# A change to a kernel

A Trainium2 kernel in raw Bass. Each change is traced through the code before it is run; then its result is given, and at the end why.

## The inputs

From the reference program:

~~~python
D_MODEL = 1024
BATCH = 1
SEQ = 512
DEPTH = 1
CHUNK = 64
Q_BLOCK = 128
NORM_EPS = 1e-5
POOL_WIDTH = D_MODEL // 2
POOL_WINDOWS = (2, 4, 8, 16)
POOL_GROUPS = len(POOL_WINDOWS)
POOL_GROUP_DIM = POOL_WIDTH // POOL_GROUPS
DIFF_HEADS = 4
DIFF_HEAD_DIM = 64
DIFF_V_DIM = 2 * DIFF_HEAD_DIM
DIFF_WIDTH = DIFF_HEADS * DIFF_V_DIM
QK_WIDTH = DIFF_HEADS * 2 * DIFF_HEAD_DIM
MIX_WIDTH = POOL_WIDTH + DIFF_WIDTH
IN_WIDTH = POOL_WIDTH + 2 * QK_WIDTH + DIFF_WIDTH
ROT_DIM = DIFF_HEAD_DIM // 4
ROPE_THETA = 500000.0
MEM_LEN = 256
X_HEADS = 4
X_HEAD_DIM = D_MODEL // X_HEADS
N_EXPERTS = 32
TOP_K = 4
D_EXPERT = D_MODEL
SWIGLU_ALPHA = 1.702
SWIGLU_LIMIT = 7.0
EXPERT_BLOCK = 128
HEAD_DIM = 64
RWKV_HEADS = 12
RWKV_WIDTH = RWKV_HEADS * HEAD_DIM
DECAY_LORA = 64
ICLR_LORA = 64
GATE_LORA = 128
ATTN_GROUPS = ((128, 1), (512, 4), (2048, 16))
HEADS_PER_GROUP = 4
ATTN_HEADS = HEADS_PER_GROUP * len(ATTN_GROUPS)
ATTN_WIDTH = ATTN_HEADS * HEAD_DIM
ATTN_BLOCK = 128
def setup_inputs(seed=0):
    out = dict(first_inputs(seed))
    for name, value in second_inputs(seed + 1).items():
        if name != "x":
            out[name + "_2"] = value
    return out
def setup_inputs(seed=0):
    import zlib
    import numpy as np
    out = dict(_drawn_inputs(seed))
    spreads = {}
    factors = {'lambda_k2': 5.774,
     'xattn_norm_g': 8.0,
     'mem_norm_g': 6.171,
     'b_gu': 32.221,
     'b_down': 35.615,
     'g_post_mix_2': 3.784,
     'w2_2': 8.0,
     'lnx_w_2': 4.282,
     'lnx_b_2': 8.0,
     'g_pre_ffn_2': 2.891,
     'g_post_ffn_2': 3.934,
     'ffn_norm_g': 4.378,
     'b_router': 6.622}
    for name, (base, spread) in spreads.items():
        noise = np.random.default_rng([zlib.crc32(name.encode()), seed]).standard_normal(out[name].shape)
        drawn = base * np.exp(spread * noise) if base else spread * noise
        out[name] = __import__('jax').numpy.asarray(drawn.astype(out[name].dtype))
    for name, factor in factors.items():
        out[name] = (out[name] * factor).astype(out[name].dtype)
    return out
~~~

## The kernel

This version passes the check below. Parts that the changes do not touch are left out, as marked.

~~~python
import math
from contextlib import ExitStack, nullcontext
import concourse.bass as bass
from concourse import mybir
from concourse.alu_op_type import AluOpType as ALU
F32 = mybir.dt.float32
F32R = mybir.dt.float32r
BF16 = mybir.dt.bfloat16
I32 = mybir.dt.int32
U32 = mybir.dt.uint32
ACT = mybir.ActivationFunctionType
AX = mybir.AxisListType
P = 128
D = 1024
KD = D // P
S = 512
NT = S // P
MEM = 256
MT = MEM // P
# ... lines 20 to 22 left out
DH = 4
HD = 64
# ... lines 25 to 30 left out
RW = 768
RT = RW // P
# ... lines 33 to 38 left out
UC = 256
# ... lines 40 to 89 left out
class Machine:
    def __init__(self, nc, ctx, dram, units):
        self.nc, self.dram, self.ctx = nc, dram, ctx
        self.ring = Ring(nc, ctx, units)
        self.psum = ctx.enter_context(nc.psum_tensor("psum", [P, 8, 512], F32))
        self.ps = [self.psum[:, i, :] for i in range(8)]
        self.X = ctx.enter_context(nc.sbuf_tensor("X", [P, NT, D], F32))
        self.cols = ctx.enter_context(nc.sbuf_tensor("cols", [P, NCOLS], F32))
        self.ident = ctx.enter_context(nc.sbuf_tensor("ident", [P, P], F32))
# ... lines 99 to 106 left out
    def sem(self, name):
        return self.ctx.enter_context(self.nc.semaphore(name))
# ... lines 109 to 113 left out
    def col(self, name, i=0, n=1):
        o, _ = COLS[name]
        return self.cols[:, o + i:o + i + n]
# ... lines 117 to 119 left out
    def row(self, name, part=P):
# ... lines 121 to 124 left out
        self.sem, self.base = m.named(name)
        self.m, self.name = m, name
    def at(self, n):
        return self.base + n
    def end(self, n):
        self.m.counts[self.name] = self.base + n
def stage_signals(m, *names):
    return [Signal(m, n) for n in names]
def start(m):
    nc = m.nc
    loaded = Signal(m, "loaded")
# ... lines 136 to 140 left out
            sp.dma_start(m.ident[:, :], m.const("ident")).then_inc(loaded.sem, 16)
# ... lines 142 to 144 left out
def norm(m, st, src, nt, eps, xn, width=D, row=None, gate=None, dst=None, parts=None, scale=None, shift=None,
         spill=None, out=None, split=None):
    nc, ps = m.nc, m.ps
    tmp = st.enter_context(nc.sbuf_tensor(m.name("norm_stats"), [P, 4, nt], F32))
    squares, mean, root, scaled, turned, loaded, rowed, stored, whole, rounded = stage_signals(
# ... lines 150 to 155 left out
    turns = dst is not None or parts is not None
    with nc.Block() as block:
# ... lines 158 to 161 left out
        def _(act):
            if row is not None:
                act.dma_start(rowb[:, :], row).then_inc(loaded.sem, 16)
            for t in range(nt):
                sink = xn if xn is not src else m.psum[:, 2 * t:2 * t + 2, :].rearrange("p a b -> p (a b)")
                sink = sink[:, t, :] if xn is not src else sink
                nc.scalar.activation(sink, src[:, t, :], ACT.Square,
                                     accum_out=tmp[:, 0, t:t + 1]).then_inc(squares.sem, 1)
# ... lines 170 to 288 left out
    def end(self, n):
        self.rounded.end(n), self.ready.end(n)
def split_tile(m, w, x, ktiles, j, bank, n=S):
    c, out = slice(j * P, (j + 1) * P), m.ps[bank][:, 0:n]
    for k in range(ktiles):
        ins = m.nc.tensor.matmul(out, w[0][:, k, c], x[0][:, k, 0:n], start=(k == 0), stop=False)
# ... lines 295 to 297 left out
        ins = m.nc.tensor.matmul(out, w[1][:, k, c], x[0][:, k, 0:n], start=False, stop=(k == ktiles - 1))
# ... lines 299 to 302 left out
def project_first(m, x, split, up, qk, v, y, tabs):
    nc, ps = m.nc, m.ps
    done, freed, loaded, angle, sines, roped, pooled, partner, pool_out, y_rounded = stage_signals(
# ... lines 306 to 312 left out
    with nc.Block() as block:
# ... lines 314 to 374 left out
        def _(dve):
# ... lines 376 to 425 left out
            dve.wait_ge(y_rounded.sem, y_rounded.at(4))
            for g in range(4):
                V.scalar_tensor_tensor(y_low[:, g, :], ps[4 + g][:, :], m.col("pool_scale", g), y_high[:, g, :].bitcast(F32),
# ... lines 429 to 431 left out
    roped.end(8), pool_out.end(4), y_rounded.end(4)
def lambda_column(m, st, neglam):
    nc = m.nc
    rows = st.enter_context(nc.sbuf_tensor("lambda_rows", [P, 2, 2, HD], F32))
    tmp = st.enter_context(nc.sbuf_tensor("lambda_tmp", [P, 8], F32))
    loaded, step, exps = stage_signals(m, "row_loaded", "lambda_step", "lambda_exp")
    with nc.Block() as block:
        @block.sync
        def _(sp):
            sp.dma_start(rows[:, :, :, :].rearrange("p a b d -> p (a b d)"), m.row("lambdas")).then_inc(loaded.sem, 16)
# ... lines 442 to 446 left out
        def _(dve):
            dve.wait_ge(loaded.sem, loaded.at(16))
            nc.vector.tensor_tensor(rows[:, :, 0, :], rows[:, :, 0, :], rows[:, :, 1, :], ALU.mult).then_inc(step.sem, 1)
            dve.wait_ge(step.sem, step.at(1))
            nc.vector.tensor_reduce(tmp[:, 0:2], rows[:, :, 0, :], AX.X, ALU.add).then_inc(step.sem, 1)
            dve.wait_ge(exps.sem, exps.at(1))
            nc.vector.scalar_tensor_tensor(neglam, tmp[:, 3:4], -LAM_INIT, tmp[:, 2:3], ALU.add, ALU.subtract)
    loaded.end(16), step.end(2), exps.end(1)
def diff_attention(m, st, qk, v, neglam, y, mod, split):
    nc, ps = m.nc, m.ps
    N = DH * NT
    sb = lambda name, shape: st.enter_context(nc.sbuf_tensor(name, shape, F32))
# ... lines 459 to 523 stand in the diff
                nc.scalar.activation(y_high[:, 4 + h, :], ps[h][:, :], ACT.Identity, scale=m.subln).then_inc(y_rounded.sem, 1)
        @block.vector
        def _(dve):
            V = nc.vector
            k = [0]
            def step(ins):
# ... lines 530 to 535 stand in the diff
                if i < N:
                    n = i % NT
                    if i >= 2:
                        dve.wait_ge(combined.sem, combined.at(i - 1))
                    for c in range(2):
                        dve.wait_ge(scored.sem, scored.at(2 * i + c + 1))
                        step(V.scalar_tensor_tensor(sc[:, i % 2, c, 0:(n + 1) * P], ps[2 * (i % 2) + c][:, 0:(n + 1) * P],
                                                    HD ** -0.5, mask[:, (3 - n) * P:S], ALU.mult, ALU.add))
                        V.tensor_reduce(stat[:, i, c, 0:1], sc[:, i % 2, c, 0:(n + 1) * P], AX.X, ALU.max,
                                        negate=True).then_inc(maxed.sem, 1)
                if 1 <= i <= N:
                    j = i - 1
                    w = (j % NT + 1) * P
                    dve.wait_ge(expd.sem, expd.at(2 * j + 2))
                    step(V.reciprocal(stat[:, j, :, 2:3], stat[:, j, :, 1:2]))
                    step(V.tensor_scalar(stat[:, j, 1, 3:4], stat[:, j, 1, 2:3], neglam, None, ALU.mult))
                    if j >= 2:
                        dve.wait_ge(turned.sem, turned.at(j - 1))
                    step(V.tensor_scalar(a[:, j % 2, 0:w], sc[:, j % 2, 0, 0:w], stat[:, j, 0, 2:3], None, ALU.mult))
                    V.scalar_tensor_tensor(a[:, j % 2, 0:w], sc[:, j % 2, 1, 0:w], stat[:, j, 1, 3:4], a[:, j % 2, 0:w],
                                           ALU.mult, ALU.add).then_inc(combined.sem, 1)
                if i >= 2:
                    j = i - 2
                    dve.wait_ge(made.sem, made.at(j + 1))
# ... lines 560 to 575 stand in the diff
                dve.wait_ge(y_rounded.sem, y_rounded.at(h + 1))
                V.scalar_tensor_tensor(y_low[:, 4 + h, :], ps[h][:, :], m.subln, y_high[:, 4 + h, :].bitcast(F32),
# ... lines 578 to 584 stand in the diff
    with nc.Block() as block:
        @block.sync
        def _(sp):
            m.ring.load(sp, 4)
            if fetch is not None:
                sp.dma_start(fetch[0][:, :, :], fetch[1].rearrange("(t p) d -> p t d", p=P)).then_inc(fetched.sem, 16)
                sp.wait_ge(fetched.sem, fetched.at(16))
        @block.tensor
        def _(pe):
            for u in range(4):
# ... lines 595 to 605 left out
        def _(dve):
            for i in range(16):
# ... lines 608 to 610 left out
                z = m.X[:, i % 4, i // 4 * UC:(i // 4 + 1) * UC]
                nc.vector.tensor_tensor(z, ps[i % 8][:, 0:UC], z, ALU.add).then_inc(freed.sem, 1)
    split.end(4), done.end(16), freed.end(16), fetched.end(16 if fetch is not None else 0)
def memory_kv(m, x, split, kT, vm, biases):
    nc, ps = m.nc, m.ps
    done, freed = stage_signals(m, "tile_done", "tile_freed")
    with nc.Block() as block:
# ... lines 618 to 635 left out
        def _(act):
            biases.load(act)
            for i in range(16):
# ... lines 639 to 642 left out
                nc.scalar.copy(dst, ps[i % 8][:, 0:UC]).then_inc(freed.sem, 1)
# ... lines 644 to 649 left out
    nc, ps = m.nc, m.ps
# ... lines 651 to 674 left out
def cross_attention(m, st, q, kT, vm, o, split):
    nc, ps = m.nc, m.ps
    N = XH * NT
    scale = XD ** -0.5
    sb = lambda name, shape: st.enter_context(nc.sbuf_tensor(name, shape, F32))
    p, pT, stat = sb("x_probs", [P, 4, MEM]), sb("x_probs_T", [P, 2, MT, S]), sb("x_stats", [P, N, 4])
    o_high, o_low = o
    scored, maxed, expd, combined, turned, turned_out, made, out_copied, vs, biased, o_rounded = stage_signals(
        m, "scored", "maxed", "exponentials", "combined", "turned", "turned_copied", "av_done", "av_copied", "soft_step",
        "exp_bias", "y_rounded")
    with nc.Block() as block:
# ... lines 686 to 718 left out
        def _(act):
            for i in range(N + 2):
                if i < N:
# ... lines 722 to 724 left out
                    nc.scalar.activation(p[:, i % 4, :], ps[i % 4][:, 0:MEM], ACT.Exp, bias=stat[:, i, 1:2], scale=scale,
                                         accum_out=stat[:, i, 2:3]).then_inc(expd.sem, 1)
# ... lines 727 to 762 left out
def route(m, st, hT, gates, slots, members, index, flag, eye):
    nc, ps = m.nc, m.ps
    sb = lambda name, shape, dt=F32: st.enter_context(nc.sbuf_tensor(name, shape, dt))
# ... lines 766 to 772 left out
    loaded, logit, step, exps, ranked, onehot, listed = stage_signals(
        m, "tables_loaded", "logits_done", "route_step", "gate_exp", "ranked", "rank_onehot", "listed")
    with nc.Block() as block:
# ... lines 776 to 779 left out
        def _(pe):
            T = nc.tensor
# ... lines 782 to 805 left out
            act.dma_start(cst[:, 0, :], m.const("before")).then_inc(loaded.sem, 16)
            act.dma_start(cst[:, 1, :], m.const("ones")).then_inc(loaded.sem, 16)
# ... lines 808 to 873 left out
        self.loaded, self.step = stage_signals(m, "biases_loaded", "bias_step")
    def load(self, act):
        m, full, loaded = self.m, self.full, self.loaded
# ... lines 877 to 880 left out
        Q, full, bias, loaded, step = self.m.nc.gpsimd, self.full, self.bias, self.loaded, self.step
# ... lines 882 to 895 left out
def experts(m, st, index, bias, eye, table, hidden):
    nc, ps, ring = m.nc, m.ps, m.ring
    sb = lambda name, shape, dt=F32: st.enter_context(nc.sbuf_tensor(name, shape, dt))
# ... lines 899 to 916 left out
    N = UE + DNN - U0
    slot = lambda n: ring.buf[:, n % NSLOT, :]
    with nc.Block() as block:
# ... lines 920 to 960 left out
        def _(pe):
            T = nc.tensor
# ... lines 963 to 972 left out
            def gate_up(n0, wait):
                for k in range(GUN):
                    wait(n0 + k)
                    for i, (xs, w) in enumerate(parts(x_high[:, k, :], x_low[:, k, :], n0 + k)):
                        for c in range(4):
                            ins = T.matmul(ps[c][:, :], xs, w[:, c * 512:(c + 1) * 512], start=(k == 0 and i == 0), stop=False)
# ... lines 979 to 984 left out
            def down(n0, wait):
                for q in range(DNN):
                    wait(n0 + q)
                    for k in range(2):
                        for i, (xs, w) in enumerate(parts(h_high[:, 2 * q + k, :], h_low[:, 2 * q + k, :], n0 + q)):
                            for c in range(2):
                                ins = T.matmul(ps[4 + c][:, :], xs, w[:, k * D + c * 512:k * D + (c + 1) * 512],
# ... lines 992 to 1139 left out
def moe_exit(m, members, bias, eye, flag, gates, slots, table, table_over, hidden, place, x, scale, shift, rr, Z, split):
    nc, ps = m.nc, m.ps
    R0, R1 = CAP // P, S // P
    N = NT * TOPK
    at = lambda kb, name, shape, dt=F32: place.at(kb, f"exit_{name}", shape, dt)
# ... lines 1145 to 1162 left out
    added, weighed, squares, mean, root, scaled, turned, whole_made, rounded, over_added, diagonal, summed, cleared = stage_signals(
# ... lines 1164 to 1174 left out
    with nc.Block() as block:
# ... lines 1176 to 1219 left out
        def _(pe):
            T = nc.tensor
# ... lines 1222 to 1318 left out
        def _(dve):
# ... lines 1320 to 1324 left out
            with when(dve):
                for r in range(R1 - R0):
                    with dve.Fori(0, E) as e:
                        i = e + r * E
                        V.tensor_tensor(oc[:, :, :], iota[:, :].unsqueeze(1).to_broadcast([P, NT, P]),
                                        members[:, :, bass.ds(e, 1)].to_broadcast([P, NT, P]), ALU.is_equal).then_inc(onehot.sem, 1)
                        V.tensor_scalar(sel[:, :], eye[:, bass.ds(e, 1)].to_broadcast([96, P]), 1.0, None, ALU.mult).then_inc(prep.sem, 1)
                        dve.wait_ge(listed.sem, i + 1)
                        V.tensor_reduce(lf[:, :], ps[6][:, 0:2], AX.X, ALU.add).then_inc(prep.sem, 1)
# ... lines 1334 to 1354 left out
            V.memset(lf[:, :], 0.0).then_inc(cleared.sem, 1)
# ... lines 1356 to 1390 left out
                weigh(t)
                if t > 0:
                    low_parts(t - 1)
            stats(NT - 1)
            low_parts(NT - 1)
    loaded.end(48), diagonal.end(NT), summed.end(NT), cleared.end(1), added.end(3 * NT), weighed.end(NT), squares.end(2 * NT), mean.end(3 * NT), root.end(NT), scaled.end(NT)
    turned.end(2 * NT), whole_made.end(2 * NT), rounded.end(2 * NT)
    for z in landed:
        z.end(16)
class Modulation:
# ... lines 1401 to 1412 stand in the diff
            u = i - 1
# ... lines 1414 to 1434 stand in the diff
        dve.wait_ge(self.turned.sem, self.turned.at(self.UNITS))
        V.tensor_tensor(out.rearrange("p q k -> p (q k)"), m.ps[7][:, UC:UC + 3 * KD], m.col("b_ada", 3 * KD * h, 3 * KD),
                        ALU.add).then_inc(self.step.sem, 1)
        dve.wait_ge(self.step.sem, self.step.at(1))
# ... lines 1439 to 1444 stand in the diff
    with nc.Block() as block:
        @block.sync
        def _(sp):
            m.ring.load(sp, 0)
        @block.tensor
        def _(pe):
            for k in range(KD):
                ins = nc.tensor.matmul(ps[k // 4][:, k % 4 * P:(k % 4 + 1) * P], columns[:, k:k + 1].to_broadcast([P, P]),
                                       m.ident[:, :], start=True, stop=True)
            ins.then_inc(done.sem, 1)
        @block.vector
        def _(dve):
            dve.wait_ge(done.sem, done.at(1))
            nc.vector.tensor_copy(row, m.psum[:, 0:2, :].rearrange("p a b -> p (a b)"))
    done.end(1)
def project_attention(m, st, x, split, qk, v, Z, rr):
    nc, ps = m.nc, m.ps
    sb = lambda name, shape, dt=F32: st.enter_context(nc.sbuf_tensor(name, shape, dt))
    rot, cs, sn, t1, t2 = sb("rot2", [P, P]), sb("cos2", [P, S]), sb("sin2", [P, S]), sb("rot2_a", [P, S]), sb("rot2_b", [P, S])
    done, freed, loaded, step, partner, roped = stage_signals(
        m, "tile_done", "tile_freed", "tables_loaded", "rope_step", "partner_used", "rot_done")
    n_qk, n_v = 2 * RT, 3 * NT
    with nc.Block() as block:
# ... lines 1468 to 1471 left out
        def _(pe):
            def turn(j):
# ... lines 1474 to 1478 left out
                nc.tensor.matmul(ps[4 + j % 4][:, :], rot[:, :], qk[:, j, :], start=True, stop=True).then_inc(roped.sem, 1)
# ... lines 1480 to 1497 left out
        def _(act):
# ... lines 1499 to 1501 left out
            for i in range(n_qk + n_v):
                if i < n_qk and i % 2 == 0:
                    split.round(act, i // 2 + 1)
                elif i >= n_qk and (i - n_qk) % NT == 0 and i + NT < n_qk + n_v:
                    split.round(act, RT + (i - n_qk) // NT + 1)
                act.wait_ge(done.sem, done.at(i + 1))
                if i < n_qk:
                    nc.scalar.copy(qk[:, i, :], ps[i % 4][:, :]).then_inc(freed.sem, 1)
                else:
                    u, t = (i - n_qk) // NT, (i - n_qk) % NT
                    nc.scalar.copy(v[:, t, u * UC:(u + 1) * UC], ps[i % 4][:, 0:UC]).then_inc(freed.sem, 1)
        @block.vector
        def _(dve):
            V = nc.vector
            def rope(j):
                dve.wait_ge(roped.sem, roped.at(j + 1))
                V.tensor_tensor(t1[:, :], qk[:, j, :], cs[:, :], ALU.mult).then_inc(step.sem, 1)
# ... lines 1519 to 1521 left out
                V.tensor_tensor(qk[:, j, :], t1[:, :], t2[:, :], ALU.add).then_inc(step.sem, 1)
# ... lines 1523 to 1537 left out
def dilated_attention(m, st, qk, v, oT, kept, kept_X, mod, split, room):
    nc, ps = m.nc, m.ps
    N = 4 * NT
    sb = lambda name, shape, dt=F32: st.enter_context(nc.sbuf_tensor(name, shape, dt))
    masks = [sb("mask4", [P, S]), sb("mask16", [P, S]), sb("mask_band", [P, 2 * P])]
    (sc, pT), stat = room, sb("dil_stats", [P, N, 4])
    loaded, scored, masked, maxed, expd, combined, turned, turned_out, made, out_copied, vs, stored, X_stored = stage_signals(
        m, "tables_loaded", "scored", "masked", "maxed", "exponentials", "combined", "turned", "turned_copied", "av_done",
        "av_copied", "soft_step", "rows_stored", "X_stored")
    def groups(n):
        b = min(2, n + 1)
        return [(1, 0, n + 1, 0), (2, 0, n + 1, n + 1), (0, n + 1 - b, b, 2 * (n + 1))]
    def blocks(n):
        return [(g, k0 + b) for g, k0, nb, _ in groups(n) for b in range(nb)]
    parts = [(len(blocks(i % NT)) + 3) // 4 for i in range(N)]
    before = [sum(parts[:i]) for i in range(N + 1)]
    with nc.Block() as block:
        @block.sync
        def _(sp):
            sp.dma_start(kept_X, m.X[:, :, :].rearrange("p a b -> p (a b)")).then_inc(X_stored.sem, 16)
            m.ring.load(sp, mod.UNITS)
# ... lines 1559 to 1594 stand in the diff
                act.dma_start(b[:, :], m.const(name)).then_inc(loaded.sem, 16)
            mod.start(act)
            for i in range(N + 1):
                if i < N:
                    w = len(blocks(i % NT)) * P
# ... lines 1600 to 1605 stand in the diff
                    if a >= 2:
                        act.wait_ge(made.sem, made.at(a - 1))
                    for q in range(parts[a]):
# ... lines 1609 to 1621 stand in the diff
                    n = i % NT
                    if i >= 2:
                        dve.wait_ge(turned.sem, turned.at(before[i - 1]))
                    for b, (g, k0, nb, at) in enumerate(groups(n)):
                        dve.wait_ge(scored.sem, scored.at(3 * i + b + 1))
                        full = 2 if b == 2 else NT
                        V.scalar_tensor_tensor(sc[:, i % 2, at * P:(at + nb) * P], ps[b][:, 0:nb * P], HD ** -0.5,
                                               masks[b][:, (full - nb) * P:full * P], ALU.mult, ALU.add).then_inc(masked.sem, 1)
                    dve.wait_ge(masked.sem, masked.at(3 * i + 3))
                    V.tensor_reduce(stat[:, i, 0:1], sc[:, i % 2, 0:len(blocks(n)) * P], AX.X, ALU.max, negate=True).then_inc(maxed.sem, 1)
                if 1 <= i <= N:
                    a = i - 1
                    dve.wait_ge(expd.sem, expd.at(a + 1))
                    V.reciprocal(stat[:, a, 2:3], stat[:, a, 1:2]).then_inc(vs.sem, 1)
                    dve.wait_ge(vs.sem, vs.at(a + 1))
                    w = len(blocks(a % NT)) * P
                    V.tensor_scalar(sc[:, a % 2, 0:w], sc[:, a % 2, 0:w], stat[:, a, 2:3], None, ALU.mult).then_inc(combined.sem, 1)
                if i >= 2:
                    a = i - 2
                    j, n = a // NT, a % NT
                    r = slice(HD * (j % 2), HD * (j % 2) + HD)
                    dve.wait_ge(made.sem, made.at(a + 1))
                    V.tensor_copy(oT[r, j // 2, n * P:(n + 1) * P], ps[6][r, 0:P]).then_inc(out_copied.sem, 1)
                if i == N:
                    split.head(dve)
            mod.finish(dve)
    loaded.end(48), scored.end(3 * N), masked.end(3 * N), maxed.end(N), expd.end(N), combined.end(N)
    turned.end(before[N]), turned_out.end(before[N]), made.end(N), out_copied.end(N), vs.end(N), stored.end(16), X_stored.end(16)
def rwkv_inputs(m, st, x, split, R, K, V, KA, B, wend, pg, bonus):
    nc, ps = m.nc, m.ps
    sb = lambda name, shape, dt=F32: st.enter_context(nc.sbuf_tensor(name, shape, dt))
    raw, wa, sq = sb("shift_in", [P, 2, 1 + S]), sb("low_rank_in", [P, S]), sb("kk_squares", [P, S])
    bonus_out = sb("bonus_out", [P, S])
    w2a2, heads, reset = sb("w2a2", [P, RW]), sb("heads", [P, P]), sb("reset", [P, S])
    sw, cs, before, a, W, Winv, Wprev, t1 = [m.X[:, i // 2, i % 2 * S:(i % 2 + 1) * S] for i in range(8)]
    loaded, done, freed, low_rank, shifted, tanhed, rated, decayed, scanned, squared, rooted, raised, product, \
        summed, totalled, step, pair_done, stored = stage_signals(
# ... lines 1659 to 1661 left out
    mu = [18, 19] + [t for j in range(RT) for t in (j, RT + j, 2 * RT + j)]
    target = [wa[:, :], pg[:, :]] + [x[:, j, :] for j in range(RT) for x in (R, K, V)]
    N = len(mu)
    with nc.Block() as block:
# ... lines 1666 to 1669 left out
        def _(pe):
            T = nc.tensor
            def kk_sums(j):
                pe.wait_ge(squared.sem, squared.at(j + 1))
                T.matmul(ps[6][:, :], heads[:, :], sq[:, :], start=True, stop=True).then_inc(summed.sem, 1)
# ... lines 1675 to 1698 left out
            bonus_sums(RT - 1)
        @block.scalar
        def _(act):
# ... lines 1702 to 1705 left out
            for i in range(N):
# ... lines 1707 to 1714 left out
                A.copy(raw[:, i % 2, 1:1 + S], ps[i % 4][:, :]).then_inc(freed.sem, 1)
# ... lines 1716 to 1805 left out
def recurrence(m, st, R, K, V, KA, B, wend, pg, bonus, y, room, split):
    nc, ps = m.nc, m.ps
# ... lines 1808 to 1827 left out
    X, BK, XT = [carve(ring, "slots", H12, HD) for _ in range(3)]
# ... lines 1829 to 1840 left out
    sb = lambda name, shape: st.enter_context(nc.sbuf_tensor(name, shape, F32))
# ... lines 1842 to 1906 left out
    with nc.Block() as block:
# ... lines 1908 to 1917 left out
        def _(pe):
            T = nc.tensor
# ... lines 1920 to 1960 left out
                    half_columns(dve_bank("X", t, l, g), U, X, g, l, 0).then_inc(d_filled.sem, 1)
# ... lines 1962 to 1986 left out
            def outputs(t):
                pe.wait_ge(d_freed.sem, d_done("SA", t, 1, 1))
                for par, r in enumerate(side):
                    bank = act_bank("Y", t, par)
                    for j in range(RT):
                        for rows in side:
                            T.matmul(bank[rows, j * HD:(j + 1) * HD], RK[rows, t % 2, 6 * par + j, :], tok[t % 2][3][rows, j, r], start=True, stop=False)
                        for rows in side:
                            last = T.matmul(bank[rows, j * HD:(j + 1) * HD], RB[rows, t % 2, 6 * par + j, :], SA[rows, j, r], start=False, stop=True)
                    last.then_inc(a_filled.sem, 1)
                banks = [dve_bank("Y", t, par) for par in range(2)]
                for j in range(RT):
                    for par, r in enumerate(side):
                        for c, rows in enumerate(side):
                            s = slice(t * P + c * HD, t * P + c * HD + HD)
                            last = T.matmul(banks[par][rows, j * HD:(j + 1) * HD], R[r, j, s], ST[r, (2 * t + c) % 3, j, :], start=True, stop=True)
                        if j == RT - 1:
                            last.then_inc(d_filled.sem, 1)
# ... lines 2005 to 2091 left out
        def _(act):
# ... lines 2093 to 2097 left out
            def copy(dst, view, *name):
                n = a_no[name]
                act.wait_ge(a_filled.sem, a_filled.at(n + 1))
                nc.scalar.copy(dst, view(ps[n % 4])).then_inc(a_freed.sem, 1)
            def outputs(t):
                if t > 0:
                    act.wait_ge(varied.sem, varied.at(t))
                for par in range(2):
                    copy(Y[:, par, :, :], as6, "Y", t, par)
# ... lines 2107 to 2112 left out
            def affine(t):
                if t > 0:
                    act.wait_ge(parted.sem, parted.at(2 * t))
                for h in range(2):
                    n = a_no["yT", t, h]
                    act.wait_ge(a_filled.sem, a_filled.at(n + 1))
                    for q in range(3):
                        j = 3 * h + q
                        ins = nc.scalar.activation(c_[:, j, :], ps[n % 4][:, q * P:(q + 1) * P], ACT.Identity,
# ... lines 2122 to 2187 left out
        def _(dve):
# ... lines 2189 to 2198 left out
            made = lambda bank, l: bank[:, 0:3 * 32].rearrange("p (q b w) -> p q b w", q=3, w=2 << l)
# ... lines 2200 to 2214 left out
            def outputs(t):
                if t > 0:
                    dve.wait_ge(a_filled.sem, a_filled.at(a_no["yT", t - 1, 1] + 1))
                dve.wait_ge(a_freed.sem, a_done("Y", t, 1))
                for par in range(2):
                    Z.tensor_tensor(y4[:, :, par, :], as6(bank("Y", t, par)), Y[:, par, :, :], ALU.add).then_inc(d_freed.sem, 1)
                dve.wait_ge(d_freed.sem, d_done("Y", t, 1))
                step_(Z.tensor_reduce(stat[:, 0, :], y12, AX.X, ALU.add))
                step_(Z.tensor_scalar(stat[:, 1, :], stat[:, 0, :], 1.0 / HD, None, ALU.mult))
                Z.tensor_tensor(y12, y12, over(stat[:, 1, :]), ALU.subtract).then_inc(centred.sem, 1)
# ... lines 2225 to 2284 left out
                                dve.wait_ge(d_freed.sem, d_done("X", t, l - 1, g))
# ... lines 2286 to 2310 left out
def merge(m, st, y, x, split, kept_oT, M):
    nc, ps = m.nc, m.ps
    sb = lambda name, shape, dt=F32: st.enter_context(nc.sbuf_tensor(name, shape, dt))
    sig, sums = sb("gate_sigmoids", [P, 4, S]), sb("merged", [P, 2, S])
    wb, oT = m.X[:, 0:2, :], m.X[:, 2, :].rearrange("p (k s) -> p k s", k=2)
    M_high, M_low = M
    loaded, done, sigmoid, freed, step, rounded, parted = stage_signals(
        m, "tables_loaded", "tile_done", "rates_done", "tile_freed", "rwkv_step", "x_rounded", "x_parted")
    with nc.Block() as block:
# ... lines 2320 to 2324 left out
        def _(pe):
            for u in range(4):
# ... lines 2327 to 2336 left out
                for j in range(2):
# ... lines 2338 to 2340 left out
                    for k in range(2):
                        ins = nc.tensor.matmul(ps[6 + j][:, :], wb[:, k, o:o + P], oT[:, k, :], start=(k == 0), stop=(k == 1))
# ... lines 2343 to 2387 left out
    nc, ps = m.nc, m.ps
    done, freed, loaded = stage_signals(m, "tile_done", "tile_freed", "tables_loaded")
    N = 4 * NT
# ... lines 2391 to 2418 left out
    nc, ps = m.nc, m.ps
    s = st.enter_context(nc.sbuf_tensor("silu_out", [P, 2, S], F32))
    done, silu, freed = stage_signals(m, "tile_done", "silu_done", "tile_freed")
# ... lines 2422 to 2451 left out
    nc, ps = m.nc, m.ps
# ... lines 2453 to 2455 left out
    N = KF // 2
# ... lines 2457 to 2508 left out
class Room:
    def __init__(self, m, st, name, kbytes, base=None):
        self.m, self.base = m, m.nc.sbuf_base if base is None else base
        if st is not None:
            st.enter_context(m.nc.sbuf_tensor(name, [P, kbytes * 256], F32))
    def at(self, kbytes, name, shape, dt=F32):
        return self.m.nc.alloc_sbuf_tensor_at(self.m.name(name), [P] + list(shape), dt, offset=self.base + int(kbytes * 1024))
# ... lines 2516 to 2534 left out
def program(nc, dram, upto=99):
    with ExitStack() as ctx:
# ... lines 2537 to 2543 left out
        new = lambda st, name, shape, dt=F32: st.enter_context(nc.sbuf_tensor(name, shape, dt))
# ... lines 2545 to 2763 left out
~~~

## The check

Each version is built for the chip and then run in the instruction-level simulator with its race detector on. The run must end, and the outputs must be finite and agree with the reference within bounds. A version can fail by a data race, a semaphore race, a deadlock, NaN or inf, wrong values, a read of memory that it has not written, or a refusal by the build. The simulator fills memory that was never written with NaN and refuses most reads of bytes that still belong to an earlier tile.

## Change 1, to the kernel above

~~~diff
--- before.py
+++ after.py
@@ -459,65 +459,77 @@
     mask, sc, a, aT = sb("mask_diff", [P, S]), sb("scores", [P, 2, 2, S]), sb("weights", [P, 2, S]), sb("weights_T", [P, 2, S])
     o, sq, stat, small = sb("o", [P, N, P]), sb("o_squares", [P, N, P]), sb("stats", [P, N, 2, 4]), sb("o_stats", [P, 4, N])
     y_high, y_low = y
-    loaded, scored, maxed, expd, combined, turned, turned_out, made, out_copied, vs, os_, oturn, y_rounded = stage_signals(
+    loaded, scored, maxed, expd, combined, turned, turned_out, made, out_copied, vs, os_, oturn, y_rounded, squared = stage_signals(
         m, "tables_loaded", "scored", "maxed", "exponentials", "combined", "turned", "turned_copied", "av_done",
-        "av_copied", "soft_step", "o_root", "o_turned", "y_rounded")
+        "av_copied", "soft_step", "o_root", "o_turned", "y_rounded", "o_squared")
     with nc.Block() as block:
         @block.sync
         def _(sp):
             m.ring.load(sp, mod.UNITS)
         @block.tensor
         def _(pe):
-            for i in range(N + 1):
-                if i < N:
-                    h, n = i // NT, i % NT
-                    if i >= 2:
-                        pe.wait_ge(maxed.sem, maxed.at(2 * (i - 2) + 2))
-                    for c in range(2):
-                        r = slice(HD * c, HD * c + HD)
-                        nc.tensor.matmul(ps[2 * (i % 2) + c][:, 0:(n + 1) * P], qk[r, h, n * P:(n + 1) * P],
-                                         qk[r, 4 + h, 0:(n + 1) * P], start=True, stop=True).then_inc(scored.sem, 1)
+            T = nc.tensor
+            def scores(i):
+                h, n = i // NT, i % NT
+                if i >= 2:
+                    pe.wait_ge(maxed.sem, maxed.at(2 * (i - 2) + 2))
+                for c in range(2):
+                    r = slice(HD * c, HD * c + HD)
+                    T.matmul(ps[2 * (i % 2) + c][:, 0:(n + 1) * P], qk[r, h, n * P:(n + 1) * P],
+                             qk[r, 4 + h, 0:(n + 1) * P], start=True, stop=True).then_inc(scored.sem, 1)
+            def turns(j):
+                pe.wait_ge(combined.sem, combined.at(j + 1))
+                if j >= 2:
+                    pe.wait_ge(turned_out.sem, turned_out.at(j - 1))
+                for b in range(j % NT + 1):
+                    last = T.transpose(ps[4 + j % 2][:, b * P:(b + 1) * P], a[:, j % 2, b * P:(b + 1) * P], m.ident[:, :])
+                last.then_inc(turned.sem, 1)
+            def outputs(j):
+                h, n = j // NT, j % NT
+                pe.wait_ge(turned_out.sem, turned_out.at(j + 1))
+                if j >= 1:
+                    pe.wait_ge(out_copied.sem, out_copied.at(j))
+                for b in range(n + 1):
+                    last = T.matmul(ps[6][:, 0:P], aT[:, j % 2, b * P:(b + 1) * P],
+                                    v[:, b, h * P:(h + 1) * P], start=(b == 0), stop=(b == n))
+                last.then_inc(made.sem, 1)
+            scores(0)
+            for i in range(N + 2):
+                if i + 1 < N:
+                    scores(i + 1)
+                if i >= 2:
+                    outputs(i - 2)
                 mod.products(pe, i)
-                if i >= 1:
-                    j = i - 1
-                    h, n = j // NT, j % NT
-                    pe.wait_ge(combined.sem, combined.at(j + 1))
-                    if j >= 2:
-                        pe.wait_ge(turned_out.sem, turned_out.at(j - 1))
-                    for b in range(n + 1):
-                        last = nc.tensor.transpose(ps[4 + j % 2][:, b * P:(b + 1) * P], a[:, j % 2, b * P:(b + 1) * P], m.ident[:, :])
-                    last.then_inc(turned.sem, 1)
-                    pe.wait_ge(turned_out.sem, turned_out.at(j + 1))
-                    if j >= 1:
-                        pe.wait_ge(out_copied.sem, out_copied.at(j))
-                    for b in range(n + 1):
-                        last = nc.tensor.matmul(ps[6][:, 0:P], aT[:, j % 2, b * P:(b + 1) * P],
-                                                v[:, b, h * P:(h + 1) * P], start=(b == 0), stop=(b == n))
-                    last.then_inc(made.sem, 1)
+                if 1 <= i <= N:
+                    turns(i - 1)
             for h in range(DH):
-                pe.wait_ge(os_.sem, os_.at(5))
+                pe.wait_ge(os_.sem, os_.at(3 + h))
                 for n in range(NT):
-                    last = nc.tensor.transpose(ps[h][:, n * P:(n + 1) * P], o[:, h * NT + n, :], m.ident[:, :])
+                    last = T.transpose(ps[h][:, n * P:(n + 1) * P], o[:, h * NT + n, :], m.ident[:, :])
                 last.then_inc(oturn.sem, 1)
         @block.scalar
         def _(act):
             act.dma_start(mask[:, :], m.const("mask_diff")).then_inc(loaded.sem, 16)
             mod.start(act)
-            for i in range(N + 1):
+            for i in range(N + 3):
                 if i < N:
                     n = i % NT
                     for c in range(2):
                         act.wait_ge(maxed.sem, maxed.at(2 * i + c + 1))
                         nc.scalar.activation(sc[:, i % 2, c, 0:(n + 1) * P], sc[:, i % 2, c, 0:(n + 1) * P], ACT.Exp,
                                              bias=stat[:, i, c, 0:1], accum_out=stat[:, i, c, 1:2]).then_inc(expd.sem, 1)
-                if i >= 1:
+                mod.copy(act, i)
+                if 1 <= i <= N:
                     j = i - 1
                     act.wait_ge(turned.sem, turned.at(j + 1))
                     if j >= 2:
                         act.wait_ge(made.sem, made.at(j - 1))
                     nc.scalar.copy(aT[:, j % 2, 0:(j % NT + 1) * P], ps[4 + j % 2][:, 0:(j % NT + 1) * P]).then_inc(turned_out.sem, 1)
-                mod.copy(act, i)
-            act.wait_ge(os_.sem, os_.at(3))
+                if i >= 3:
+                    j = i - 3
+                    act.wait_ge(out_copied.sem, out_copied.at(j + 1))
+                    nc.scalar.activation(sq[:, j, :], o[:, j, :], ACT.Square, accum_out=small[:, 0, j:j + 1]).then_inc(squared.sem, 1)
+            act.wait_ge(os_.sem, os_.at(1))
             nc.scalar.activation(small[:, 2, :], small[:, 1, :], ACT.Sqrt).then_inc(expd.sem, 1)
             for h in range(DH):
                 act.wait_ge(oturn.sem, oturn.at(h + 1))
@@ -530,6 +542,7 @@
                 k[0] += 1
                 ins.then_inc(vs.sem, 1)
                 dve.wait_ge(vs.sem, vs.at(k[0]))
+            mod.clear(dve)
             dve.wait_ge(loaded.sem, loaded.at(16))
             step(V.tensor_scalar(m.subln, m.col("subln_g"), 1.0 - LAM_INIT, None, ALU.mult))
             for i in range(N + 2):
@@ -560,16 +573,14 @@
                     V.tensor_copy(o[:, j, :], ps[6][:, 0:P]).then_inc(out_copied.sem, 1)
                 if i == N:
                     split.head(dve)
-            dve.wait_ge(out_copied.sem, out_copied.at(N))
-            V.tensor_tensor(sq[:, :, :], o[:, :, :], o[:, :, :], ALU.mult).then_inc(os_.sem, 1)
-            dve.wait_ge(os_.sem, os_.at(1))
-            V.tensor_reduce(small[:, 0, :], sq[:, :, :], AX.X, ALU.add).then_inc(os_.sem, 1)
-            dve.wait_ge(os_.sem, os_.at(2))
+            dve.wait_ge(squared.sem, squared.at(N))
             V.tensor_scalar(small[:, 1, :], small[:, 0, :], 1.0 / P, EPS1, ALU.mult, ALU.add).then_inc(os_.sem, 1)
             dve.wait_ge(expd.sem, expd.at(2 * N + 1))
             V.reciprocal(small[:, 3, :], small[:, 2, :]).then_inc(os_.sem, 1)
-            dve.wait_ge(os_.sem, os_.at(4))
-            V.tensor_tensor(o[:, :, :], o[:, :, :], small[:, 3, :].unsqueeze(2).to_broadcast([P, N, P]), ALU.mult).then_inc(os_.sem, 1)
+            dve.wait_ge(os_.sem, os_.at(2))
+            for h in range(DH):
+                z = o[:, h * NT:(h + 1) * NT, :]
+                V.tensor_tensor(z, z, small[:, 3, h * NT:(h + 1) * NT].unsqueeze(2).to_broadcast([P, NT, P]), ALU.mult).then_inc(os_.sem, 1)
             vs.end(k[0])
             mod.finish(dve)
             for h in range(DH):
@@ -578,7 +589,7 @@
                                        ALU.mult, ALU.subtract)
     y_rounded.end(DH)
     loaded.end(16), scored.end(2 * N), maxed.end(2 * N), expd.end(2 * N + 1), combined.end(N), turned.end(N)
-    turned_out.end(N), made.end(N), out_copied.end(N), os_.end(5), oturn.end(DH)
+    turned_out.end(N), made.end(N), out_copied.end(N), os_.end(2 + DH), squared.end(N), oturn.end(DH)
 def add_projection(m, x, split, fetch=None):
     nc, ps = m.nc, m.ps
     done, freed, fetched = stage_signals(m, "tile_done", "tile_freed", "tokens_loaded")
@@ -1401,12 +1412,16 @@
     def __init__(self, m, st, out, half):
         self.m, self.out, self.half = m, out, half
         sb = lambda name, shape: st.enter_context(m.nc.sbuf_tensor(m.name(name), shape, F32))
-        self.silu_c, self.row = sb("silu_c", [P, KD]), sb("mod_row", [1, 2, UC])
-        self.silu, self.made, self.copied, self.turned, self.step = stage_signals(
-            m, "silu_done", "mod_made", "mod_copied", "mod_turned", "mod_step")
+        self.silu_c, self.row, self.ones = sb("silu_c", [P, KD, 32]), sb("mod_row", [P, 2, UC]), sb("mod_ones", [P, 1])
+        self.silu, self.made, self.copied, self.turned, self.step, self.cleared = stage_signals(
+            m, "silu_done", "mod_made", "mod_copied", "mod_turned", "mod_step", "mod_cleared")
     UNITS = 3 * D // UC
+    def clear(self, dve):
+        self.m.nc.vector.memset(self.silu_c[:, :, :], 0.0).then_inc(self.cleared.sem, 1)
+        self.m.nc.vector.memset(self.ones[:, :], 1.0).then_inc(self.cleared.sem, 1)
     def start(self, act):
-        self.m.nc.scalar.activation(self.silu_c[:, :], self.m.col("c", 0, KD), ACT.Silu).then_inc(self.silu.sem, 1)
+        act.wait_ge(self.cleared.sem, self.cleared.at(1))
+        self.m.nc.scalar.activation(self.silu_c[:, :, 0], self.m.col("c", 0, KD), ACT.Silu).then_inc(self.silu.sem, 1)
     def products(self, pe, i):
         m, T = self.m, self.m.nc.tensor
         if 1 <= i <= self.UNITS:
@@ -1414,21 +1429,23 @@
             pe.wait_ge(self.copied.sem, self.copied.at(i))
             for j in range(2):
                 last = T.matmul(m.ps[7][:, UC + 2 * u + j:UC + 2 * u + j + 1], self.row[:, u % 2, j * P:(j + 1) * P],
-                                m.ident[0:1, 0:1], start=True, stop=True)
+                                self.ones[:, :], start=True, stop=True)
             last.then_inc(self.turned.sem, 1)
         if i < self.UNITS:
             if i == 0:
                 pe.wait_ge(self.silu.sem, self.silu.at(1))
+                pe.wait_ge(self.cleared.sem, self.cleared.at(2))
             w = m.ring.take(pe, KD)
             for k in range(KD):
-                ins = T.matmul(m.ps[7][0:1, 0:UC], self.silu_c[:, k:k + 1], w[:, k, :], start=(k == 0), stop=(k == KD - 1))
+                q = slice(32 * (k % 4), 32 * (k % 4) + 32)
+                ins = T.matmul(m.ps[7][q, 0:UC], self.silu_c[:, k, :], w[:, k, :], start=(k < 4), stop=(k >= 4))
                 if k == 0:
                     m.ring.release(ins)
             ins.then_inc(self.made.sem, 1)
     def copy(self, act, i):
         if i < self.UNITS:
             act.wait_ge(self.made.sem, self.made.at(i + 1))
-            self.m.nc.scalar.copy(self.row[:, i % 2, :], self.m.ps[7][0:1, 0:UC]).then_inc(self.copied.sem, 1)
+            self.m.nc.scalar.copy(self.row[:, i % 2, :], self.m.ps[7][:, 0:UC]).then_inc(self.copied.sem, 1)
     def finish(self, dve):
         m, V, h = self.m, self.m.nc.vector, self.half
         out = self.out[:, 3 * h:3 * h + 3, :]
@@ -1439,6 +1456,7 @@
         V.scalar_tensor_tensor(out[:, 1, :], out[:, 1, :], 1.0, m.col("g_pre_ffn" if h else "g_pre_mix", 0, KD), ALU.add, ALU.mult)
         V.tensor_tensor(out[:, 2, :], out[:, 2, :], m.col("g_post_ffn" if h else "g_post_mix", 0, KD), ALU.mult)
         self.silu.end(1), self.made.end(self.UNITS), self.copied.end(self.UNITS), self.turned.end(self.UNITS), self.step.end(1)
+        self.cleared.end(2)
 def gate_row(m, columns, row):
     nc, ps = m.nc, m.ps
     done, = stage_signals(m, "tile_done")
@@ -1559,36 +1577,45 @@
             sp.wait_ge(X_stored.sem, X_stored.at(16))
         @block.tensor
         def _(pe):
-            for i in range(N + 1):
-                if i < N:
-                    j, n = i // NT, i % NT
-                    r = slice(HD * (j % 2), HD * (j % 2) + HD)
-                    if i >= 1:
-                        pe.wait_ge(masked.sem, masked.at(3 * i))
-                    for b, (g, k0, nb, _) in enumerate(groups(n)):
-                        c = (4 * g + j) // 2
-                        nc.tensor.matmul(ps[b][:, 0:nb * P], qk[r, c, n * P:(n + 1) * P], qk[r, RT + c, k0 * P:(k0 + nb) * P],
-                                         start=True, stop=True).then_inc(scored.sem, 1)
+            T = nc.tensor
+            def scores(i):
+                j, n = i // NT, i % NT
+                r = slice(HD * (j % 2), HD * (j % 2) + HD)
+                if i >= 1:
+                    pe.wait_ge(masked.sem, masked.at(3 * i))
+                for b, (g, k0, nb, _) in enumerate(groups(n)):
+                    c = (4 * g + j) // 2
+                    T.matmul(ps[b][:, 0:nb * P], qk[r, c, n * P:(n + 1) * P], qk[r, RT + c, k0 * P:(k0 + nb) * P],
+                             start=True, stop=True).then_inc(scored.sem, 1)
+            def turns(a):
+                bl = blocks(a % NT)
+                pe.wait_ge(combined.sem, combined.at(a + 1))
+                if a >= 1:
+                    pe.wait_ge(turned_out.sem, turned_out.at(before[a]))
+                for b in range(len(bl)):
+                    last = T.transpose(ps[3 + b // 4][:, b % 4 * P:(b % 4 + 1) * P], sc[:, a % 2, b * P:(b + 1) * P], m.ident[:, :])
+                    if b % 4 == 3 or b == len(bl) - 1:
+                        last.then_inc(turned.sem, 1)
+            def outputs(a):
+                j, n = a // NT, a % NT
+                bl = blocks(n)
+                pe.wait_ge(turned_out.sem, turned_out.at(before[a + 1]))
+                if a >= 1:
+                    pe.wait_ge(out_copied.sem, out_copied.at(a))
+                for b, (g, kb) in enumerate(bl):
+                    h = 4 * g + j
+                    last = T.matmul(ps[6][HD * (j % 2):HD * (j % 2) + HD, 0:P], v[:, kb, h * HD:(h + 1) * HD],
+                                    pT[:, a % 2, b * P:(b + 1) * P], start=(b == 0), stop=(b == len(bl) - 1))
+                last.then_inc(made.sem, 1)
+            scores(0)
+            for i in range(N + 2):
+                if i + 1 < N:
+                    scores(i + 1)
+                if i >= 2:
+                    outputs(i - 2)
                 mod.products(pe, i)
-                if i >= 1:
-                    a = i - 1
-                    j, n = a // NT, a % NT
-                    bl = blocks(n)
-                    pe.wait_ge(combined.sem, combined.at(a + 1))
-                    if a >= 1:
-                        pe.wait_ge(turned_out.sem, turned_out.at(before[a]))
-                    for b in range(len(bl)):
-                        last = nc.tensor.transpose(ps[3 + b // 4][:, b % 4 * P:(b % 4 + 1) * P], sc[:, a % 2, b * P:(b + 1) * P], m.ident[:, :])
-                        if b % 4 == 3 or b == len(bl) - 1:
-                            last.then_inc(turned.sem, 1)
-                    pe.wait_ge(turned_out.sem, turned_out.at(before[a + 1]))
-                    if a >= 1:
-                        pe.wait_ge(out_copied.sem, out_copied.at(a))
-                    for b, (g, kb) in enumerate(bl):
-                        h = 4 * g + j
-                        last = nc.tensor.matmul(ps[6][HD * (j % 2):HD * (j % 2) + HD, 0:P], v[:, kb, h * HD:(h + 1) * HD],
-                                                pT[:, a % 2, b * P:(b + 1) * P], start=(b == 0), stop=(b == len(bl) - 1))
-                    last.then_inc(made.sem, 1)
+                if 1 <= i <= N:
+                    turns(i - 1)
         @block.scalar
         def _(act):
             for b, name in zip(masks, ("mask_mod4", "mask_mod16", "mask_band")):
@@ -1600,6 +1627,7 @@
                     act.wait_ge(maxed.sem, maxed.at(i + 1))
                     nc.scalar.activation(sc[:, i % 2, 0:w], sc[:, i % 2, 0:w], ACT.Exp, bias=stat[:, i, 0:1],
                                          accum_out=stat[:, i, 1:2]).then_inc(expd.sem, 1)
+                mod.copy(act, i)
                 if i >= 1:
                     a = i - 1
                     w = len(blocks(a % NT))
@@ -1609,13 +1637,13 @@
                         n = min(4, w - 4 * q) * P
                         act.wait_ge(turned.sem, turned.at(before[a] + q + 1))
                         nc.scalar.copy(pT[:, a % 2, 4 * q * P:4 * q * P + n], ps[3 + q][:, 0:n]).then_inc(turned_out.sem, 1)
-                mod.copy(act, i)
             act.wait_ge(out_copied.sem, out_copied.at(N))
             act.dma_start(kept, oT[:, :, :].rearrange("p a s -> p (a s)")).then_inc(stored.sem, 16)
             act.wait_ge(stored.sem, stored.at(16))
         @block.vector
         def _(dve):
             V = nc.vector
+            mod.clear(dve)
             dve.wait_ge(loaded.sem, loaded.at(48))
             for i in range(N + 2):
                 if i < N:
~~~

### Trace

1. Hunks in diff order.
 - `diff_attention` signals: new `squared` on name "o_squared".
 - PE block: split into `scores`, `turns`, `outputs`. Score i+1 is issued one trip early and output i-2 one trip late. Banks 0-3, 4-5, 6 and 7. The final transposes wait `os_.at(3 + h)`.
 - ACT block: loop to N+3, `mod.copy` ahead of the `aT` copy, Square of `o[:, j, :]` into `sq` and `small[:, 0, j]`. Sqrt waits `os_.at(1)`.
 - DVE block: `mod.clear(dve)`. The square and reduce are removed, and the scaling of `o` is cut into four.
 - Ends: `os_.end(2 + DH)`, `squared.end(N)`.
 - `Modulation`: `silu_c` [P, 8, 32], `row` [P, 2, 256], `ones` [P, 1], new semaphore `cleared`. Products go to four 32-partition strips of bank 7, the turn contracts 128 partitions with ones, and the copy takes 128 partitions.
 - `dilated_attention`: the same PE reordering, `mod.copy` moved earlier, `mod.clear`.

2. Does PE deadlock in `diff_attention` (N = 16)? First trips: `scores(0)`. At i=0: `scores(1)` with no wait, then `products(0)`, which waits for `silu` 1 and `cleared` 2. DVE issues `mod.clear` before any wait, and ACT waits only for `cleared` 1 before Silu. At i=1: `scores(2)` waits `maxed` 2, made by DVE trip 0. `products(1)` waits `copied` 1, ACT trip 0 after exp(0). `turns(0)` waits `combined` 1, DVE trip 1, which needs `scored` 4 (already issued) and `expd` 2 (ACT trip 0). At i=2: `outputs(0)` waits `turned_out` 1, ACT trip 1, which needs `turned` 1 from PE trip 1.

3. Middle trip i=8: `scores(9)` waits `maxed` 16, DVE trip 7. `outputs(6)` waits `turned_out` 7 (ACT trip 7) and `out_copied` 6 (DVE trip 7 copies j=5, needing `made` 6 from PE trip 7). `products(8)` waits `copied` 8, ACT trip 7. `turns(7)` waits `combined` 8, DVE trip 8, and `turned_out` 6. DVE reaches `combined` 8 before its own wait on `made` 7. ACT trip 8 needs `maxed` 18, modulation product 9, `turned` 8, `made` 6 and `out_copied` 6. Each comes from PE or DVE trip 8 or earlier, ahead of anything that waits for ACT trip 8.

4. Last trips: i=16 does `outputs(14)` and `turns(15)`; i=17 does `outputs(15)`. DVE trip 17 copies j=15. ACT trip 18 squares j=15 on `out_copied` 16. `made`, `turned`, `turned_out` and `squared` all end at 16, matching the printed ends. No cycle.

5. Does the deeper pipeline overwrite a live buffer?
 - Score banks: `scores(i)` waits `maxed.at(2 * (i - 2) + 2)`. The reduce carrying that increment follows the `step` wait on the PSUM reader, so the bank pair is free.
 - Bank 4 + j%2: transposes of j wait `turned_out.at(j - 1)`, the copy of j-2.
 - `aT` slot j%2: ACT waits `made.at(j - 1)`, the output of j-2, its last reader.
 - `a` slot j%2: DVE waits `turned.at(j - 1)`, transposes of j-2.
 - Bank 6: `out_copied.at(j)`.

 Each has two slots or one bank, and each wait matches that count.

6. The removed DVE square: which waits went with it? ACT reads `o[:, j, :]` after `out_copied.at(j + 1)`. DVE reads `small[:, 0, :]` after `squared.at(N)`, which also proves ACT has finished with `o` and, through ACT, that DVE's copies have landed. The `os_` counts are tensor_scalar 1, reciprocal 2, and the four scalings 3 to 6. Sqrt waits 1, DVE waits 2, and PE waits 3, 4, 5, 6. Slice h covers `o` rows 4h to 4h+3, exactly what transpose group h reads. `expd` 2N+1 still comes from Sqrt alone, since Square increments `squared`. The broadcast has shape [P, 4, 128] as z does. Banks 0-3 were last read by DVE before `os_` reached 3.

7. Do the four accumulation groups in bank 7 clear one another? k=0..3 have `start` true at partitions 0, 32, 64, 96; k=4..7 add to the same strips. The Trainium skill's PSUM page says a first matmul clears bits in the bank only on the quadrants that it writes, so four groups in different quadrants are independent. The turn matmul starts over all four quadrants, but in `products` it stands before k=0 of the new unit and after the old unit's k=7. Matmuls start and complete in program order. Bits are cleared, not data, so columns UC..UC+23 keep their results.

8. Is the value right? Strip q holds chunks k=q and k=q+4 in its row 0, and zeros in its other 31 rows, because `silu_c[:, k, 1:32]` is zero and the weights are finite. All 128 partitions are written, so the wider `scalar.copy` meets no unwritten bytes. Contracting `row[:, u % 2, j * P:(j + 1) * P]` [128, 128] with `ones` [128, 1] adds the four partial sums into one column. Twelve units times two columns gives 24 = 3·KD, what `finish` reads.

9. Operands: stationary [128, 32], moving [128, 256], output [32, 256] at starts 0/32/64/96. The skill's TensorE page lists those column tile positions, and the width of 32 fits each. An allocator or builder check specific to partition 96 is not among the printed lines. The strided Silu output is an ordinary SBUF write.

10. Who writes `silu_c` and `ones` first? DVE memsets raise `cleared` to 1 and 2, in that order on one strict queue. ACT waits 1 before overwriting column 0, so the two writes are ordered. PE waits `silu` 1 and `cleared` 2 at i == 0. Both printed functions that take `mod` call `clear`. `cleared.end(2)` advances the base for the next half.

11. Bank 7 between engines: `products(i)` waits `copied.at(i)` before any write, so ACT has read unit i-1. `row` slot i%2 is rewritten by copy i after product i, which stands behind turn i-2 on PE. `finish` waits `turned` 12, and turn 11 waited `copied` 12, so DVE reads alone.

12. `dilated_attention`, N = 16, parts 1, 2, 2, 3 per head. At i=4, `scores(5)` waits `masked` 15, DVE trip 4. That trip needs `scored` 15 (`scores(4)`, PE trip 3) and `turned` at before[3] = 5 (`turns(2)`, PE trip 3). DVE trip 3 needed `made` 2, from `outputs(1)` at PE trip 3. All are earlier than the waiting instruction. `outputs(2)` waits `turned_out` 5, ACT trip 3; `turns(3)` waits `turned_out` at before[3] = 5 and `combined` 4.

13. Its buffers: `pT` slot a%2 is rewritten after `made.at(a - 1)`, output a-2. `sc` slot i%2 is rewritten after `turned.at(before[i - 1])`, turns of i-2. Banks 3-5 wait for all copies of a-1, and bank 6 waits `out_copied.at(a)`. The last trip, i=17, issues `outputs(15)`; DVE trip 17 copies it, and ACT's store waits `out_copied` 16.

14. Space and left-out lines: `silu_c` grows by 992 bytes per partition and `ones` adds a column; `row` already reserved 2 KiB on every partition. The total cannot be formed. The ring and `split.head` are left out, with their calls in the same order on each engine.

15. Weighing: no cycle, unordered access or miscount was found. The riskiest new access is the quartered accumulation in bank 7 read over 128 partitions. `start=(k < 4)` with quadrant-wise clearing, and `copied.at(i)` for the reader, close it. The remaining doubt is a builder rule on strip 96 or the unseen space total. The forecast is a pass.

Verdict before the run: it passes the check (chance of passing: 82 in 100).

### Result

The version passed the check.

## Why change 1 passed

A near version failed with a data race:

~~~text
PsumBankConflict: PSUM bank conflict (core 0): PE WRITE(psum) and the earlier DVE READ(psum) both use PSUM bank 6, partitions 0-31, and nothing orders them: the earlier instruction is DVE instruction #108 and engine PE is only synchronized with DVE instructions through #107.
Prior Instruction I-1622 : DVE TensorCopy wait:S[av_done]>=1 out=[dt.float32@o_set:[[2048, 128], [1, 128]]] in=[dt.float32@psum_set+3072:[[4096, 128], [1, 128]]]  update:S[av_copied]++1
[cut]
~~~

From that version to this one:

~~~diff
--- before.py
+++ after.py
@@ -488,8 +488,8 @@
                 h, n = j // NT, j % NT
                 pe.wait_ge(turned_out.sem, turned_out.at(j + 1))
-                if j >= 2:
-                    pe.wait_ge(out_copied.sem, out_copied.at(j - 1))
+                if j >= 1:
+                    pe.wait_ge(out_copied.sem, out_copied.at(j))
                 for b in range(n + 1):
-                    last = T.matmul(ps[6][:, j % 2 * P:j % 2 * P + P], aT[:, j % 2, b * P:(b + 1) * P],
+                    last = T.matmul(ps[6][:, 0:P], aT[:, j % 2, b * P:(b + 1) * P],
                                     v[:, b, h * P:(h + 1) * P], start=(b == 0), stop=(b == n))
                 last.then_inc(made.sem, 1)
@@ -571,5 +571,5 @@
                     j = i - 2
                     dve.wait_ge(made.sem, made.at(j + 1))
-                    V.tensor_copy(o[:, j, :], ps[6][:, j % 2 * P:j % 2 * P + P]).then_inc(out_copied.sem, 1)
+                    V.tensor_copy(o[:, j, :], ps[6][:, 0:P]).then_inc(out_copied.sem, 1)
                 if i == N:
                     split.head(dve)
@@ -1601,9 +1601,9 @@
                 bl = blocks(n)
                 pe.wait_ge(turned_out.sem, turned_out.at(before[a + 1]))
-                if a >= 2:
-                    pe.wait_ge(out_copied.sem, out_copied.at(a - 1))
+                if a >= 1:
+                    pe.wait_ge(out_copied.sem, out_copied.at(a))
                 for b, (g, kb) in enumerate(bl):
                     h = 4 * g + j
-                    last = T.matmul(ps[6][HD * (j % 2):HD * (j % 2) + HD, a % 2 * P:a % 2 * P + P], v[:, kb, h * HD:(h + 1) * HD],
+                    last = T.matmul(ps[6][HD * (j % 2):HD * (j % 2) + HD, 0:P], v[:, kb, h * HD:(h + 1) * HD],
                                     pT[:, a % 2, b * P:(b + 1) * P], start=(b == 0), stop=(b == len(bl) - 1))
                 last.then_inc(made.sem, 1)
@@ -1670,5 +1670,5 @@
                     r = slice(HD * (j % 2), HD * (j % 2) + HD)
                     dve.wait_ge(made.sem, made.at(a + 1))
-                    V.tensor_copy(oT[r, j // 2, n * P:(n + 1) * P], ps[6][r, a % 2 * P:a % 2 * P + P]).then_inc(out_copied.sem, 1)
+                    V.tensor_copy(oT[r, j // 2, n * P:(n + 1) * P], ps[6][r, 0:P]).then_inc(out_copied.sem, 1)
                 if i == N:
                     split.head(dve)
~~~

The tightest place is bank 6. `outputs(i - 2)` now runs one trip late, after `scores(i + 1)`; as before the change, the output of j can become ready while DVE is still copying j-1. Both use `ps[6][:, 0:P]`. What keeps them apart is `pe.wait_ge(out_copied.sem, out_copied.at(j))` under `if j >= 1`: every output after the first waits for the previous copy.

The near version gave even and odd j separate 128-column halves of bank 6 and waited only `out_copied.at(j - 1)` from `j >= 2`. Output 1 therefore had no wait on copy 0. The message shows that copy: a DVE TensorCopy into `o_set` from `psum_set+3072` (6 × 512, the even half) after `S[av_done]>=1`, against an unordered PE write to bank 6. PE knew DVE only through #107; the copy is #108. The writer is not named; likely it is the first matmul of output 1, in the other half.

The deciding rule is stated by the message (same bank, partitions 0-31) and by the Trainium skill's PSUM page: guard PSUM by bank × quadrant, not by address. Disjoint columns of one bank still collide.

`dilated_attention` has the same single-bank form and waits `out_copied.at(a)`; in the near version the `masked` wait in `scores(i + 1)` still puts most outputs there behind the previous copy, so its halves would likely conflict only in the last three trips, which issue no scores; this was not run.

The trace in hindsight. The forecast was right. Step 5 decided it, briefly: bank 6 is one bank and its wait is `out_copied.at(j)`, the copy of j-1; step 13 does the same for `dilated_attention`. Step 15 ranked bank 7's quartered accumulation as riskiest; the near run broke at bank 6, which step 5 had closed without stating that the rule goes by bank. Steps 9 and 14 left a strip-96 builder rule, the space total and left-out ring lines open. The pass settles that this build accepts the strips and the space; it settles nothing about the chip.

To carry over. When matmul outputs are moved later in a software pipeline, check that each PSUM write waits for the last reader of the whole bank × quadrant; splitting one bank into column halves does not permit a looser wait.
